# A change to a kernel

A Trainium2 kernel in raw Bass. Each change is traced through the code before it is run; then its result is given, and at the end why.

## The inputs

From the reference program:

~~~python
D_MODEL = 1024
BATCH = 1
SEQ = 256
DEPTH = 2
HEAD_DIM = 64
N_Q_A = 16
N_KV_A = 2
GROUP_A = N_Q_A // N_KV_A
WINDOW = 128
BLOCK = 128
N_H_B = 16
ROT_DIM = HEAD_DIM // 4
ROPE_THETA = 500000.0
D_FF = -(-8 * D_MODEL // (3 * 256)) * 256
N_MIXERS = 2
N_A = (DEPTH + 1) // 2
N_B = DEPTH // 2
QKV_A = (N_Q_A + 2 * N_KV_A) * HEAD_DIM
QKV_B = 3 * N_H_B * HEAD_DIM
EPS = 1e-6
DEPTH_2 = 1
D_MIX = D_MODEL
D_A = D_MIX // 2
D_B = D_MIX - D_A
N_HEADS_A = 8
HEAD_DIM_A = D_A // N_HEADS_A
N_GROUPS_B = 8
GROUP_DIM_B = D_B // N_GROUPS_B
CHUNK = 128
CONV_WIDTH = 31
D_IN = 2 * D_A + 2 * D_B
D_FF_2 = -(-8 * D_MODEL // (3 * 256)) * 256
N_MOD = 6
_drawn_inputs = setup_inputs
def setup_inputs(seed=0):
    out = dict(first_inputs(seed))
    for name, value in second_inputs(seed + 1).items():
        if name != "x":
            out[name + "_2"] = value
    return out
def setup_inputs(seed=0):
    import zlib
    import numpy as np
    out = dict(_drawn_inputs(seed))
    spreads = {}
    factors = {'ada_b': 3.793,
     'norm1_g': 4.121,
     'q_norm_a': 8.0,
     'k_norm_a': 8.0,
     'sinks_a': 6.178,
     'b_in_2': 6.057,
     'a_ln_g_2': 18.811,
     'a_ln_b_2': 43.473,
     'b_conv_b_2': 4.953,
     'b_gn_g_2': 7.866,
     'b_gn_b_2': 40.211,
     'out_norm_a_g_2': 3.547,
     'out_norm_b_g_2': 2.994,
     'a_spatial_b_2': 4.201,
     'norm2_g_2': 4.137,
     'ada_f_b_2': 2.717}
    for name, (base, spread) in spreads.items():
        noise = np.random.default_rng([zlib.crc32(name.encode()), seed]).standard_normal(out[name].shape)
        drawn = base * np.exp(spread * noise) if base else spread * noise
        out[name] = __import__('jax').numpy.asarray(drawn.astype(out[name].dtype))
    for name, factor in factors.items():
        out[name] = (out[name] * factor).astype(out[name].dtype)
    return out
~~~

## The kernel

This version passes the check below. Parts that the changes do not touch are left out, as marked.

~~~python
from contextlib import ExitStack
import numpy as np
import concourse.bass as bass
from concourse import mybir
F32 = mybir.dt.float32
F32R = mybir.dt.float32r
BF16 = mybir.dt.bfloat16
I32 = mybir.dt.int32
ALU = mybir.AluOpType
ACT = mybir.ActivationFunctionType
AX_X = mybir.AxisListType.X
P = 128
D = 1024
T = 256
KT = D // P
HD = 64
DFF = 2816
FT = DFF // P
# ... lines 19 to 25 stand in the diff
ROT = HD // 4
SCALE = HD ** -0.5
NEG = -1e30
UNITS = [("qkv_a", 5), ("wo_a", 4), ("gu0", 22), ("dn0", 11), ("qkv_b", 12), ("wo_b", 4), ("gu1", 22),
         ("dn1", 11), ("w_in", 8), ("w_out", 4), ("gu2", 22), ("dn2", 11)]
BANKS = [("qkv_a", 2), ("wo_a", 2), ("gu0", 11), ("dn0", 3), ("qkv_b", 6), ("wo_b", 2), ("gu1", 11),
         ("dn1", 3), ("w_in", 4), ("w_out", 2), ("gu2", 11), ("dn2", 3)]
def starts(counts):
    at, out = 0, {}
    for name, n in counts:
        out[name] = at
        at += n
    return out
# ... lines 39 to 49 stand in the diff
MODS_BY_OUT = [6, 18, 30]
MODS_BY_DOWN = [12, 24, 36]
QA_GROUPS = [[0], [1, 2, 3, 4], [5, 6, 7, 8]]
QA_ROWS = [8, 0, 1, 2, 3, 4, 5, 6, 7]
QA_PRODUCT = [0, 4, 5, 6, 7, 0, 1, 2, 3]
ROWS = [("ada_b", 96), ("ada_b_2", 48), ("ada_f_b", 16), ("norm2_g", 16), ("norm1_g_2", 8),
        ("norm2_g_2", 8), ("norm_f_g", 8), ("b_in_2", 16), ("b_conv_b_2", 4), ("b_gn_g_2", 4),
        ("b_gn_b_2", 4), ("out_norm_a_g_2", 4), ("out_norm_b_g_2", 4), ("gap", 20),
        ("norm1_g", 16), ("q_norm_a", 1), ("k_norm_a", 1), ("b_conv_w_2", 4 * CONV)]
COL = starts(ROWS)
N_ROWS = sum(n for _, n in ROWS)
# ... lines 61 to 81 left out
C_INVF, C_ROPE, C_KEEP, C_EPS, C_HALFPI, C_ONE = range(6)
# ... lines 83 to 90 left out
    for base in (0, HD):
# ... lines 92 to 101 left out
    for base in (0, HD):
# ... lines 103 to 125 left out
def build(nc, a, out):
    ctx = ExitStack()
    with ctx:
        def sb(name, shape, dt=F32, stack=ctx):
            return stack.enter_context(nc.sbuf_tensor(name, shape, dt))
        def ps(name, shape):
            return ctx.enter_context(nc.psum_tensor(name, shape, F32))
        def sem(name):
            return ctx.enter_context(nc.semaphore(name))
# ... lines 135 to 140 left out
        XH = sb("XH", [P, KT, T], F32R)
        XL = sb("XL", [P, KT, T], F32R)
        TMP = sb("TMP", [P, KT, T])
        CONST = sb("CONST", [P, K_W])
        VC = sb("VC", [P, N_ROWS])
        MOD = sb("MOD", [P, 160])
        COND = sb("COND", [P, 2 * KT])
        PART = sb("PART", [P, 16 * (40 - FOLDED)])
        COEF = sb("COEF", [P, KT])
        STD = sb("STD", [P, 2])
        RSTD = sb("RSTD", [P, 2])
# ... lines 152 to 158 left out
        with s1:
# ... lines 160 to 176 left out
            QRS = sb("QRS", [P, 3, 16], F32, s1)
# ... lines 178 to 181 left out
            SM = sb("SM", [P, 2, 6, 4], F32, s1)
# ... lines 183 to 194 left out
        s3 = ExitStack()
        with s3:
            Y0 = sb("Y0", [P, 4, CONV - 1 + T], F32, s3)
            CV = sb("CV", [P, 4, T], F32, s3)
            UG = sb("UG", [P, 4, T], F32, s3)
            VX = sb("VX", [P, 2, DA], F32, s3)
            WSP = sb("WSP", [P, 8, P], F32, s3)
            TRIL = sb("TRIL", [P, P], F32, s3)
            WT = sb("WT", [P, 8, P], F32, s3)
            BSB = sb("BSB", [P, 4, P], F32, s3)
            LNG = sb("LNG", [P, DA], F32, s3)
            LNB = sb("LNB", [P, DA], F32, s3)
            BV = sb("BV", [P, DA], F32, s3)
            SG = sb("SG", [P, 4, T], F32, s3)
            VN = sb("VN", [P, 2, DA], F32, s3)
# ... lines 210 to 215 stand in the diff
            UL = sb("UL", [P, KT, T + 2], F32R, s5)
        s4 = ExitStack()
        with s4:
            XO = sb("XO", [P, KT, T], F32, s4)
# ... lines 220 to 225 left out
        M = ps("M", [P, 8, T])
        AUX = ps("AUX", [P, 8, T])
        MB = M[:, :, :].rearrange("p (b h) t -> p b (h t)", h=2)
        AB4 = AUX[:, :, :].rearrange("p (b h) t -> p b (h t)", h=2)
# ... lines 230 to 237 stand in the diff
            return CONST[:, K0["cols"] + i:K0["cols"] + i + 1]
        def vc(name, i, n=1):
            return VC[:, COL[name] + i:COL[name] + i + n]
        def mod(layer, chunk, i, n=1):
            at = layer * 48 + chunk * 8 + i
            return MOD[:, at:at + n]
        IDENT, ROTM, BLK, ONES, TNEG, ONEG = (kc(n) for n in ("ident", "rot", "blk", "ones", "tneg", "oneg"))
        XTOK = TMP[:, :, :].rearrange("p (m a) t -> p m (a t)", m=2)
        landed = [sem(f"landed{i}") for i in range(4)]
        h_ready, l_ready, w_used, bank_done = sem("h_ready"), sem("l_ready"), sem("w_used"), sem("bank_done")
        a_landed = [sem(f"a_landed{i}") for i in range(2)]
        early_landed = [[sem(f"early_landed{i}_{h}") for h in range(2)] for i in range(len(EARLY))]
        a_chain, acc_red, mod_ready, acc_turned, part_ready = (sem(n) for n in ("a_chain", "acc_red", "mod_ready", "acc_turned", "part_ready"))
        x_ready, sq_ready, sq_sum, ssq_ready, std_ready = (sem(n) for n in ("x_ready", "sq_ready", "sq_sum", "ssq_ready", "std_ready"))
        rstd_ready, rstd_spread, coef_ready, t_ready = (sem(n) for n in ("rstd_ready", "rstd_spread", "coef_ready", "t_ready"))
        hh_ready, xin_ready = sem("hh_ready"), sem("xin_ready")
        uh_ready, ul_ready, rb_ready, bi_ready, first_scaled = (sem(n) for n in ("uh_ready", "ul_ready", "rb_ready", "bi_ready", "first_scaled"))
        silu_ready, midf_ready, midh_ready, mid_ready = (sem(n) for n in ("silu_ready", "midf_ready", "midh_ready", "mid_ready"))
        crows_in, const_in, early_rows_in, late_rows_in, x_in, pos_in, misc_in = (
            sem(n) for n in ("crows_in", "const_in", "early_rows_in", "late_rows_in", "x_in", "pos_in", "misc_in"))
        c_turned, cond_ready, rows_turned, vc_ready, x_turned = (sem(n) for n in ("c_turned", "cond_ready", "rows_turned", "vc_ready", "x_turned"))
        masks_ready, ang_v, ang_s, trig_ready, sink_ready, gain_ready = (
            sem(n) for n in ("masks_ready", "ang_v", "ang_s", "trig_ready", "sink_ready", "gain_ready"))
        qa_sq, qa_gain, qa_ssq, qa_std, qa_rs, qa_spread, qa_n, qa_rot, qa_c, qa_t2, qa_q, ks_t, ks_ready, v_turn, v_turned, va_ready = (
            sem(n) for n in ("qa_sq", "qa_gain", "qa_ssq", "qa_std", "qa_rs", "qa_spread", "qa_n", "qa_rot", "qa_c", "qa_t2", "qa_q", "ks_t", "ks_ready", "v_turn", "v_turned", "va_ready"))
        sa_s, sa_m, sa_mr, sa_nm, sa_d, sa_p, sa_e, sa_t, sa_r, sa_pn, sa_tr, sa_ptc, sa_o = (
            sem(n) for n in ("sa_s", "sa_m", "sa_mr", "sa_nm", "sa_d", "sa_p", "sa_e", "sa_t", "sa_r", "sa_pn", "sa_tr", "sa_ptc", "sa_o"))
        qb_ev, sb_z, sb_zp, sb_az, sb_ex, sb_ln, sb_sp, sb_e, sb_a, sb_o = (
# ... lines 266 to 274 stand in the diff
        def kp(w):
            return w.rearrange("(t p) n -> p t n", p=P)
        ada_src = [kp(a["ada_w"][0]), kp(a["ada_w"][1]), kp(a["ada_w_2"][0]), kp(a["ada_f_w"])]
        gate_src = [kp(a["w_gate"][0]), kp(a["w_gate"][1]), kp(a["w_ffn_in_2"][0])[:, :, 0:DFF]]
# ... lines 279 to 282 left out
        in_src, out_src = kp(a["w_in_2"][0]), kp(a["w_out_2"][0])
# ... lines 284 to 296 left out
        def load_rows(engine, tiles, loaded):
            for name, r, n, tile, at in row_pieces():
                if tile not in tiles:
                    continue
                src = a[name]
# ... lines 302 to 314 left out
        def _(sp):
# ... lines 316 to 327 left out
            def ada_block(b):
                ada_load(ada_src[b // 12], 512 * (b % 12), b)
# ... lines 330 to 334 left out
            def load_square(base, k, src, col, half=None):
                unit_free(base, k)
                s, t0 = slot(base, k), 4 * (k % 2 if half is None else half)
                for q in range(2):
                    sp.dma_start(RAW[:, s, 1024 * q:1024 * q + 1024].rearrange("p (t n) -> p t n", t=2),
                                 src[:, t0 + 2 * q:t0 + 2 * q + 2, col:col + 512]).then_inc(landed[s], 16)
            def load_gate_up(layer, base, k, col, i=0):
# ... lines 342 to 345 left out
                sp.dma_start(view[:, :, 256:512], up_src[layer][:, t0:t0 + 4, bass.ds(col, 256)]).then_inc(landed[s], 16)
            def load_down(layer, base, k, row, i=0):
# ... lines 348 to 350 left out
                for q in range(2):
                    sp.dma_start(RAW[:, s, 1024 * q:1024 * q + 1024].rearrange("p (t n) -> p t n", t=1),
                                 down_src[layer][:, bass.ds(rows[q], 1), :]).then_inc(landed[s], 16)
            def feed_forward(layer):
                base, (b0, steps) = U0[f"gu{layer}"], GU_BLOCKS[layer]
                def step(i, before, first):
                    b = b0 + before
                    for k in range(4):
                        load_gate_up(layer, base + 4 * before, k, i * 512 + (512 * before + 256 * (k // 2)), i)
# ... lines 360 to 369 stand in the diff
                for k in range(2):
                    load_down(layer, base, k, 2 * k)
                if 5 in steps:
                    ada_block(GU_BLOCKS[layer][0] + 5)
                with sp.Fori(0, 2) as i:
                    for k in range(2, 6):
                        load_down(layer, base, k, i * 8 + 2 * k, i)
                        if k % 2 == 1 and b0 is not None:
                            b = b0 + k // 4
# ... lines 379 to 401 left out
            for g in range(6):
                for k in range(2):
                    load_square(U0["qkv_b"], 2 * g + k, qkv_b_src, QKV_B_COLS[g])
                if g in (1, 4):
                    ada_block(QKV_B_BLOCKS[g // 3])
            for k in range(4):
                if k == 2:
                    ada_block(QKV_B_BLOCKS[2])
# ... lines 410 to 421 stand in the diff
                sp.dma_start(out[0, m * P:(m + 1) * P, :], OUT[:, m, :]).then_inc(o_stored, 16)
            sp.wait_ge(o_stored, 32)
        @block.gpsimd
        def _(pool):
# ... lines 426 to 430 left out
            def square_sum(n):
# ... lines 432 to 436 left out
                pool.tensor_tensor(SQS[:, :], TMP[:, 0, :], TMP[:, 1, :], ALU.add).then_inc(sq_sum, 1)
                for j in range(2, 4 if n in (0, 6) else KT):
                    pool.wait_ge(sq_ready, KT * n + j + 1)
                    pool.wait_ge(sq_sum, sums_added(n, j - 1))
                    pool.tensor_tensor(SQS[:, :], SQS[:, :], TMP[:, j, :], ALU.add).then_inc(sq_sum, 1)
# ... lines 442 to 444 left out
            pool.dma_start(WSP[:, :, :], a["a_spatial_w_2"][0].rearrange("h t s -> t h s")).then_inc(mx_in, 16)
            pool.dma_start(TRIL[:, :], a["tril"]).then_inc(mx_in, 16)
            for e in range(2):
                pool.dma_start(BSB[HD * e:HD * e + HD, :, :],
                               a["a_spatial_b_2"][0].rearrange("(j e) t -> e j t", e=2)[e].partition_broadcast(HD)).then_inc(mx_in, 16)
# ... lines 450 to 455 stand in the diff
        def _(act):
            act.dma_start(CONST[:, :], a["kept"]).then_inc(const_in, 16)
            act.dma_start(POSI[:, :], a["positions"][0].partition_broadcast(P)).then_inc(pos_in, 16)
            def high(base, k, i=0):
                s = slot(base, k)
                act.wait_ge(landed[s], landed_by(base, k, i))
                if base + k >= 4:
                    act.wait_ge(w_used, base + k - 3 + 4 * i)
                act.activation(WH[:, s, :], RAW[:, s, :], ACT.Copy).then_inc(h_ready, 1)
# ... lines 465 to 602 left out
            def sa_exp(b):
# ... lines 604 to 606 left out
                for e in range(2):
                    for blk, lo, hi in ((0, 0, P), (1, P, 3 * P)):
                        root = 4 * (b % 4) + 2 * blk + e
                        act.activation(PR[:, b % 2, e, lo:hi], MB[:, 2 - 2 * (b % 2) + e, lo:hi], ACT.Exp,
                                       scale=QRS[:, 1 + b // 4, root:root + 1],
                                       bias=SM[:, b % 2, 1, 2 * e + blk:2 * e + blk + 1],
# ... lines 613 to 615 left out
            def sa_divide(b):
                act.wait_ge(sa_r, b + 1)
                p = b % 2
                for e in range(2):
                    for blk, lo, hi in ((0, 0, P), (1, P, 3 * P)):
                        act.activation(PR[:, p, e, lo:hi], PR[:, p, e, lo:hi], ACT.Copy,
                                       scale=SM[:, p, 5, 2 * e + blk:2 * e + blk + 1]).then_inc(sa_pn, 1)
# ... lines 623 to 641 left out
            def qb_copy(g):
                if g % 3 < 2:
                    dst, at = (QB, KB)[g % 3], 4 * (g // 3)
                    for n in range(4):
# ... lines 646 to 651 left out
                        act.activation(dst[:, at + n, :], M[:, 4 * (g % 2) + n, :], ACT.Copy,
                                       scale=SCALE if g % 3 == 0 else 1.0).then_inc(qb_ev, 1)
# ... lines 654 to 702 left out
            sb_high(7)
            feed_forward(1)
            base = U0["w_in"]
            high(base, 0)
# ... lines 707 to 715 stand in the diff
                act.wait_ge(first_scaled, 13 + j)
                act.activation(SG[:, j, :], SG[:, j, :], ACT.Sigmoid, bias=BI[:, j:j + 1]).then_inc(mx_sg, 1)
            high(base, 5)
# ... lines 719 to 775 stand in the diff
                act.wait_ge(o_turned, q + 1)
                act.activation(OUT[:, q // 2, 512 * (q % 2):512 * (q % 2) + 512], MB[:, q, :], ACT.Copy).then_inc(o_copied, 1)
        @block.vector
        def _(dve):
            GAINS = [("norm1_g", 0), ("norm2_g", 0), ("norm1_g", 8), ("norm2_g", 8), ("norm1_g_2", 0),
                     ("norm2_g_2", 0), ("norm_f_g", 0)]
            def low(base, k, i=0):
                s = slot(base, k)
                dve.wait_ge(h_ready, base + k + 1 + 4 * i)
                dve.tensor_tensor(WL[:, s, :], RAW[:, s, :], WH[:, s, :], ALU.subtract).then_inc(l_ready, 1)
            def ada_sum(b, second, i=0, rows=range(KT)):
                for kt in rows:
                    w = EARLY[b if b < len(EARLY) else 0][:, kt, :]
                    scale = COND[:, KT * second + kt:KT * second + kt + 1]
                    if b < len(EARLY):
                        if kt % 4 == 0:
                            dve.wait_ge(early_landed[b][kt // 4], 16)
                    elif kt % 4 == 0:
                        dve.wait_ge(a_landed[kt // 4], 16 * (b + 1 - len(EARLY)) + 16 * i)
                    acc = ACC[:, acc_slot(b), :]
                    if kt == 0 and b > FOLDED:
                        dve.wait_ge(acc_turned, b - FOLDED + i)
                    elif kt == 0 and b >= len(EARLY):
                        dve.wait_ge(acc_red, b)
                    elif kt == 0 and b >= 2:
                        dve.wait_ge(acc_red, b - 1)
                    if kt == 0:
                        dve.tensor_scalar(acc, w, scale, None, ALU.mult).then_inc(a_chain, 1)
                    else:
                        dve.wait_ge(a_chain, 8 * b + kt + 8 * i)
                        dve.scalar_tensor_tensor(out=acc, in0=w, scalar=scale, in1=acc,
                                                 op0=ALU.mult, op1=ALU.add).then_inc(a_chain, 1)
                    if kt == KT - 1 and b >= FOLDED:
                        ada_part(b, i)
# ... lines 810 to 820 left out
            def fold_bias(f):
                b, n = FOLDS[f][0], len(FOLDS[f])
                dve.wait_ge(acc_red, FOLDED + f + 1)
                at = slice(4 * b, 4 * b + 4 * n)
                dve.tensor_tensor(MOD[:, at], ADP[:, 0:4 * n], VC[:, at], ALU.add).then_inc(mod_ready, n)
# ... lines 826 to 890 left out
            def feed_forward(layer, before):
                base, m0 = U0[f"gu{layer}"], FT * layer
                b0, steps = GU_BLOCKS[layer]
# ... lines 894 to 962 left out
                b0 = DN_BLOCKS[layer]
# ... lines 964 to 1011 left out
            for q, part in enumerate(two_pi_parts()):
                dve.wait_ge(ang_v, 4 + q)
                src, dst = (A0, A1) if q % 2 == 0 else (A1, A0)
# ... lines 1015 to 1200 left out
            for q in range(2):
                dve.tensor_tensor(BI[:, 2 * q:2 * q + 2], FIRST_BIAS[q], vc("b_in_2", 12 + 2 * q, 2), ALU.add).then_inc(bi_ready, 1)
            for n in range(4):
                dve.tensor_tensor(SG[:, n, :], FIRST[n][:, 0:T], RB[:, :], ALU.mult).then_inc(first_scaled, 1)
# ... lines 1205 to 1210 stand in the diff
                dve.wait_ge(mx_sg, j + 1)
# ... lines 1212 to 1229 stand in the diff
            dve.wait_ge(mx_y0, 4)
# ... lines 1231 to 1263 stand in the diff
            for m in range(2):
                dve.wait_ge(v_rs, m + 1)
                dve.scalar_tensor_tensor(out=VN[:, m, :], in0=VX[:, m, :], scalar=VST[:, m, 4:5], in1=LNG[:, :],
                                         op0=ALU.mult, op1=ALU.mult).then_inc(v_n, 1)
# ... lines 1268 to 1298 stand in the diff
                else:
                    dve.wait_ge(w_used, U0["w_out"] + 3)
                add_tile(2, 2, n, MODS_BY_OUT[2])
            def before_ffn_mix():
                coefficients(5)
                add_out("w_out", 2, 1)
# ... lines 1305 to 1308 left out
        def _(pe):
# ... lines 1310 to 1313 left out
            def unit(base, k, i, taus, kts, x_of, first, last, by_rows=None, between=None):
                s = slot(base, k)
                pe.wait_ge(l_ready, base + k + 1 + 4 * i)
                width = 2048 // len(kts)
                if by_rows is not None and not last:
                    for q, kt in enumerate(kts):
                        xh, xl = x_of(kt)
                        pe.wait_ge(hh_ready, KT * by_rows + kt + 1)
                        for n, (tau, col) in enumerate(taus):
                            cols = slice(q * width + col, q * width + col + P)
                            pe.matmul(M[:, tau, :], WH[:, s, cols], xh, start=first and q == 0 and tau % 2 == 0, stop=False,
                                      skip_group_check=True)
                            pe.matmul(M[:, tau, :], WL[:, s, cols], xh, start=False, stop=False, skip_group_check=True)
                        pe.wait_ge(xin_ready, KT * by_rows + kt + 1)
                        for n, (tau, col) in enumerate(taus):
                            cols = slice(q * width + col, q * width + col + P)
                            mm = pe.matmul(M[:, tau, :], WH[:, s, cols], xl, start=False, stop=False, skip_group_check=True)
                    mm.then_inc(w_used, 1)
                    return
                pairs = [(q, n) for n in range(len(taus)) for q in range(len(kts))]
                if by_rows is not None:
                    pairs = [(q, n) for q in range(len(kts)) for n in range(len(taus))]
                for at, (q, n) in enumerate(pairs):
                    if by_rows is not None and n == 0:
                        pe.wait_ge(xin_ready, KT * by_rows + kts[q] + 1)
                    tau, col = taus[n]
                    xh, xl = x_of(kts[q])
                    cols = slice(q * width + col, q * width + col + P)
                    ends = last and q == len(kts) - 1
                    mm = three(M[:, tau, :], WH[:, s, cols], WL[:, s, cols], xh, xl,
                               first and q == 0 and tau % 2 == 0, ends)
                    if at == len(pairs) - 1:
                        mm.then_inc(w_used, 1)
                    elif ends and tau % 2 == 1:
                        mm.then_inc(bank_done, 1)
                    if between is not None and q == len(kts) - 1 and n < len(taus) - 1:
                        between[n]()
            def operand(kt):
                return XH[:, kt, :], XL[:, kt, :]
            def group(base, g, st, i=0, fill=None):
                taus = [(4 * st + n, n * P) for n in range(4)]
# ... lines 1355 to 1432 left out
            def token_means(sums, squares, columns, first, last):
                n = columns.shape[1]
                for m in range(2):
                    mm = pe.matmul(sums[:, n * m:n * m + n], squares[:, m * P:(m + 1) * P], columns,
                                   start=first and m == 0, stop=last, skip_group_check=True)
                return mm
            def spread(out_ap, columns, at, step=1):
                for m in range(2):
                    col = columns[:, at + step * m:at + step * m + 1]
                    mm = pe.matmul(out_ap[:, m * P:(m + 1) * P], col.to_broadcast([P, out_ap.shape[0]]), IDENT,
                                   start=True, stop=True, skip_group_check=True)
                return mm
            def feed_forward(layer):
                base, m0 = U0[f"gu{layer}"], FT * layer
                b0, steps = GU_BLOCKS[layer]
# ... lines 1448 to 1558 left out
            unit(base, 3, 0, sets[1], range(0, 4), operand, True, False,
                 between=[lambda: None, lambda: [qa_mean(i) for i in range(1, 5)], lambda: qa_turn(1)])
            ada_reduce(5)
            unit(base, 4, 0, sets[1], range(4, 8), operand, False, True,
                 between=[lambda: qa_turn(2), lambda: qa_turn(3), lambda: qa_turn(4)])
# ... lines 1564 to 1585 left out
            def sa_rows(b):
# ... lines 1587 to 1595 left out
                for e in range(2):
                    mm = pe.matmul(outs[e][:, P:2 * P], VA[:, 1, kv], PT[:, b % 2, e, 2 * P:3 * P], start=False, stop=True,
                                   skip_group_check=True)
# ... lines 1599 to 1742 left out
            unit(U0["wo_b"], 2, 0, last_rows[0], range(4, 8), heads, False, True, by_rows=4)
            unit(U0["wo_b"], 3, 0, last_rows[1], range(4, 8), heads, False, True)
# ... lines 1745 to 1747 left out
            group(base, 1, 1, 0, 6)
            pe.wait_ge(mx_tril, 1)
            pe.wait_ge(mx_sg, 4)
            for h in range(8):
# ... lines 1752 to 1794 stand in the diff
                    mm = token_means(ON_SUMS[turn], TMP[:, 4 * (1 - turn) + j, :], ONES[:, 0:1], j == 0, j == 3)
                mm.then_inc(on_ssq, 1)
# ... lines 1797 to 1826 stand in the diff
                for j in range(KT):
                    if m == 0:
                        pe.wait_ge(xo_ready, j + 1)
                    mm = pe.transpose(M[:, 4 * m + j // 2, (j % 2) * P:(j % 2) * P + P], XO[:, j, m * P:(m + 1) * P], IDENT)
# ... lines 1831 to 1852 left out
~~~

## The check

Each version is built for the chip and then run in the instruction-level simulator with its race detector on. The run must end, and the outputs must be finite and agree with the reference within bounds. A version can fail by a data race, a semaphore race, a deadlock, NaN or inf, wrong values, a read of memory that it has not written, or a refusal by the build. The simulator fills memory that was never written with NaN and refuses most reads of bytes that still belong to an earlier tile. The race detector takes semaphore waits and drains, with what follows from them, as order. Queue order serves between TensorE's matmuls and transposes, except in the row-tile case below; on another engine it does not order a compute instruction's write after an earlier compute instruction's read, whatever the distance. It also counts as data races, when nothing orders them, two engines on one PSUM bank and 32-partition quadrant, reads included; two matmuls from different row tiles of one tiling mode into one bank and quadrant; and two Pool instructions in which different Q7 cores both read or both write the same 16 partitions, the cores being counted from each operand's start partition. A wait on an engine's compute instruction covers its earlier compute instructions. Most reads of SBUF or PSUM bytes last written under another tensor's name are refused, padding included.

## Change 1, to the kernel above

~~~diff
--- before.py
+++ after.py
@@ -19,7 +19,8 @@
 FG = FT // 2
 DA = 512
 CONV = 31
-PE_TAPS = 18
+PE_TAPS = 11
+DVE_TAPS = 15
 DIAGS = 8
 EPS = 1e-6
 THETA = 500000.0
@@ -39,11 +40,10 @@
 STICK_UNITS = [[9], [10], [11], [12], [], [13], [], [14], [], [15], [], [], [], [], [], []]
 U0 = starts(UNITS)
 BD = starts(BANKS)
-GU_BLOCKS = [(11, range(6)), (24, range(6)), (35, range(5))]
+GU_BLOCKS = [(11, range(6)), (24, range(6)), (34, range(6))]
 DN_BLOCKS = [17, 30, None]
 QKV_B_BLOCKS = [21, 22, 23]
 QKV_B_COLS = [0, 1024, 2048, 512, 1536, 2560]
-MIX_BLOCK = 34
 FOLDED = 10
 FOLDS = [range(b, min(b + 4, 40)) for b in range(FOLDED, 40, 4)]
 MODS_BY_NORM = [4, 10, 16, 22, 28, 34, 40]
@@ -210,6 +210,8 @@
             VST = sb("VST", [P, 2, 8], F32, s3)
             GSTD = sb("GSTD", [P, 16], F32, s3)
             GRS = sb("GRS", [P, 16], F32, s3)
+            PP = sb("PP", [P, 2, T], F32, s3)
+            CENT = sb("CENT", [P, P], F32, s3)
         s5 = ExitStack()
         with s5:
             UH = sb("UH", [P, KT, T + 2], F32R, s5)
@@ -230,8 +232,10 @@
         ADP = AUX[:, 6, 0:16]
         FIRST = [AB4[:, 1, 0:T + 2], AB4[:, 2, 0:T + 2], MB[:, 0, 0:T + 2], MB[:, 1, 0:T + 2]]
         FIRST_BIAS = [AB4[:, 1:3, T], MB[:, 0:2, T]]
-        ON_SUMS = [M[:, 1, 0:2], AUX[:, 5, 32:34]]
-        ON_SPREAD = [M[:, 0, :], AUX[:, 4, :]]
+        ON_SUMS = [AUX[:, 5, 32:34], AUX[:, 1, 0:2]]
+        ON_SPREAD = [AUX[:, 4, :], AUX[:, 0, :]]
+        GN_SPREAD = [AUX[:, q, :] for q in (6, 7, 4, 5)]
+        YA = VX[:, :, :].rearrange("p m d -> p (m d)").rearrange("p (j t) -> p j t", t=T)
         def kc(name, n=P):
             return CONST[:, K0[name]:K0[name] + n]
         def cc(i):
@@ -266,9 +270,10 @@
             sem(n) for n in ("qb_ev", "sb_z", "sb_zp", "sb_az", "sb_ex", "sb_ln", "sb_sp", "sb_e", "sb_a", "sb_o"))
         mx_in, mx_tril, mx_wt_t, mx_wt, mx_pad, mx_sg, mx_y0, cv_c, dg_ready, dg_used, cv_ready, ug_ready = (
             sem(n) for n in ("mx_in", "mx_tril", "mx_wt_t", "mx_wt", "mx_pad", "mx_sg", "mx_y0", "cv_c", "dg_ready", "dg_used", "cv_ready", "ug_ready"))
+        cent_ready, pool_product, pool_sum, gn_copied = (sem(n) for n in ("cent_ready", "pool_product", "pool_sum", "gn_copied"))
         v_x, v_g, v_mu, v_c, v_s2, v_sd, v_rs, v_n, v_b = (sem(n) for n in ("v_x", "v_g", "v_mu", "v_c", "v_s2", "v_sd", "v_rs", "v_n", "v_b"))
-        gn_mu, gn_c, gn_sq, gn_var, gn_std, gn_rs, gn_spread, gn_n, yb_ready = (
-            sem(n) for n in ("gn_mu", "gn_c", "gn_sq", "gn_var", "gn_std", "gn_rs", "gn_spread", "gn_n", "yb_ready"))
+        gn_c, gn_sq, gn_var, gn_std, gn_rs, gn_spread, gn_n, yb_ready = (
+            sem(n) for n in ("gn_c", "gn_sq", "gn_var", "gn_std", "gn_rs", "gn_spread", "gn_n", "yb_ready"))
         sp_done, ya_t, ya_ready = sem("sp_done"), sem("ya_t"), sem("ya_ready")
         on_sq, on_ssq, on_std, on_rs, on_spread, on_t = (sem(n) for n in ("on_sq", "on_ssq", "on_std", "on_rs", "on_spread", "on_t"))
         xo_ready, o_turned, o_copied, o_stored = (sem(n) for n in ("xo_ready", "o_turned", "o_copied", "o_stored"))
@@ -360,10 +365,11 @@
                         if k % 2 == 1:
                             col = i * 512 + 512 * (first % 12 + b - first)
                             ada_load(ada_src[first // 12], col, b, i, (k // 2,))
-                step(0, 0, b0)
-                before = 0 if layer == 2 else 1
-                with sp.Fori(1 - before, 5 - before) as i:
-                    step(i, before, b0 + 1)
+                peeled = 2 if layer == 2 else 1
+                for s in range(peeled):
+                    step(0, s, b0 + s)
+                with sp.Fori(peeled - 1, 4) as i:
+                    step(i, 1, b0 + peeled)
                 for k in range(2):
                     load_gate_up(layer, base + 20, k, 5 * 512)
                 base, b0 = U0[f"dn{layer}"], DN_BLOCKS[layer]
@@ -410,12 +416,10 @@
                 load_square(U0["wo_b"], k, wo_b_src, 512 * (k % 2), k // 2)
             feed_forward(1)
             for g in range(4):
-                if g == 3:
-                    ada_block(MIX_BLOCK)
                 for k in range(2):
                     load_square(U0["w_in"], 2 * g + k, in_src, IN_COLS[g])
             for k in range(4):
-                load_square(U0["w_out"], k, out_src, 512 * (k % 2), 1 - k // 2)
+                load_square(U0["w_out"], k, out_src, 512 * (k % 2), k // 2)
             feed_forward(2)
             for m in range(2):
                 sp.wait_ge(o_copied, 2 * m + 2)
@@ -450,6 +454,22 @@
             pool.dma_start(LNG[:, :], a["a_ln_g_2"][0].partition_broadcast(P)).then_inc(mx_in, 16)
             pool.dma_start(LNB[:, :], a["a_ln_b_2"][0].partition_broadcast(P)).then_inc(mx_in, 16)
             pool.dma_start(BV[:, :], a["b_in_2"][0, DA:2 * DA].partition_broadcast(P)).then_inc(mx_in, 16)
+            pool.wait_ge(mx_pad, 1)
+            pool.wait_ge(mx_y0, 4)
+            last_taps = range(PE_TAPS + DVE_TAPS, CONV)
+            for at, k in enumerate(last_taps):
+                for j in range(4):
+                    w = VC[:, COL["b_conv_w_2"] + 4 * k + j:COL["b_conv_w_2"] + 4 * k + j + 1]
+                    if at == 0:
+                        pool.tensor_scalar(TMP[:, j, :], Y0[:, j, k:k + T], w, None, ALU.mult).then_inc(pool_sum, 1)
+                        continue
+                    n = 4 * (at - 1) + j
+                    if n >= 2:
+                        pool.wait_ge(pool_sum, 4 + n - 1)
+                    pool.tensor_scalar(PP[:, n % 2, :], Y0[:, j, k:k + T], w, None, ALU.mult).then_inc(pool_product, 1)
+                    pool.wait_ge(pool_product, n + 1)
+                    pool.wait_ge(pool_sum, n + 1)
+                    pool.tensor_tensor(TMP[:, j, :], TMP[:, j, :], PP[:, n % 2, :], ALU.add).then_inc(pool_sum, 1)
             for n in range(5, 7):
                 square_sum(n)
         @block.scalar
@@ -707,9 +727,12 @@
             high(base, 1)
             norm(4, base)
             act.preload_act_table(ACT.Sigmoid)
-            def diagonal(k, slot_, i=0):
-                w = COL["b_conv_w_2"] + slot_ % 4
-                act.activation(WSP[:, slot_, :], IDENT, ACT.Copy, scale=VC[:, bass.ds(k * 4 + w, 1)]).then_inc(dg_ready, 1)
+            def diagonals(k):
+                for j in range(4):
+                    if k >= 2:
+                        act.wait_ge(dg_used, 4 * (k - 2) + j + 1)
+                    w = COL["b_conv_w_2"] + 4 * k + j
+                    act.activation(WSP[:, 4 * (k % 2) + j, :], CENT[:, :], ACT.Copy, scale=VC[:, w:w + 1]).then_inc(dg_ready, 1)
             high(base, 4)
             for j in range(4):
                 act.wait_ge(bi_ready, 8)
@@ -719,57 +742,65 @@
             act.wait_ge(mx_wt_t, 1)
             for q in range(2):
                 act.activation(WT[:, 4 * q:4 * q + 4, :], AB4[:, q, :].rearrange("p (h t) -> p h t", h=4), ACT.Copy).then_inc(mx_wt, 1)
-            for q in range(DIAGS):
-                diagonal(q // 4, q)
             high(base, 6)
             high(base, 7)
-            with act.Fori(1, PE_TAPS // 2) as i:
-                for q in range(DIAGS):
-                    act.wait_ge(dg_used, i * DIAGS + (q - DIAGS + 1))
-                    diagonal(i * 2 + q // 4, q)
-            act.preload_act_table(ACT.Sqrt)
-            for j in range(4):
-                act.wait_ge(gn_c, j + 1)
-                act.activation(TMP[:, 4 + j, :], CV[:, j, :], ACT.Square).then_inc(gn_sq, 1)
-            act.wait_ge(gn_var, 1)
-            act.activation(GSTD[:, :], AUX[:, 5, 0:16], ACT.Sqrt, bias=cc(C_EPS)).then_inc(gn_std, 1)
             act.preload_act_table(ACT.Gelu)
-            high(U0["w_out"], 0)
+            act.wait_ge(cent_ready, 1)
+            for k in range(2):
+                diagonals(k)
             for m in range(2):
                 act.wait_ge(v_x, m + 1)
                 act.activation(VN[:, m, :], VX[:, m, :], ACT.Gelu, accum_out=VST[:, m, 0:1]).then_inc(v_g, 1)
-            high(U0["w_out"], 1)
+            high(U0["w_out"], 0)
             for m in range(2):
                 act.wait_ge(v_c, m + 1)
                 act.activation(VN[:, m, :], VX[:, m, :], ACT.Square, accum_out=VST[:, m, 2:3]).then_inc(v_s2, 1)
             for m in range(2):
                 act.wait_ge(v_s2, m + 1)
                 act.activation(VST[:, m, 3:4], VST[:, m, 2:3], ACT.Sqrt, scale=1.0 / DA, bias=cc(C_EPS)).then_inc(v_sd, 1)
-            for j in range(4):
-                act.wait_ge(gn_n, j + 1)
-                act.activation(SG[:, j, :], CV[:, j, :], ACT.Silu, scale=vc("b_gn_g_2", j), bias=vc("b_gn_b_2", j)).then_inc(yb_ready, 1)
-            for j in range(4):
-                act.wait_ge(yb_ready, j + 1)
-                act.activation(TMP[:, 4 + j, :], SG[:, j, :], ACT.Square).then_inc(on_sq, 1)
+            act.preload_act_table(ACT.Gelu)
             for j in range(4):
                 wait_tile("w_in", 3, j, base + 7)
                 act.activation(UG[:, j, :], M[:, 4 + j, :], ACT.Gelu, bias=vc("b_in_2", j)).then_inc(ug_ready, 1)
-            def out_norm(turn):
-                q = 1 - turn
+            act.preload_act_table(ACT.Sqrt)
+            high(U0["w_out"], 1)
+            def squares(turn, rows, ready):
+                for j in range(4):
+                    act.wait_ge(ready, j + 1)
+                    act.activation(TMP[:, 4 * (1 - turn) + j, :], rows[:, j, :], ACT.Square).then_inc(on_sq, 1)
+            def out_root(turn):
                 act.wait_ge(on_ssq, turn + 1)
                 if turn == 1:
                     act.wait_ge(on_rs, 1)
                 act.activation(STD[:, :], ON_SUMS[turn], ACT.Sqrt, scale=float(D // DA), bias=cc(C_EPS)).then_inc(on_std, 1)
+            def out_highs(turn):
                 for j in range(4):
                     act.wait_ge(on_t, 4 * turn + j + 1)
-                    act.activation(XH[:, 4 * q + j, :], TMP[:, 4 * q + j, :], ACT.Copy).then_inc(hh_ready, 1)
-            out_norm(0)
+                    act.activation(XH[:, 4 * turn + j, :], TMP[:, 4 * (1 - turn) + j, :], ACT.Copy).then_inc(hh_ready, 1)
+            for k in range(2, 6):
+                diagonals(k)
+            squares(0, UG, ya_ready)
+            diagonals(6)
+            out_root(0)
+            diagonals(7)
+            diagonals(8)
+            out_highs(0)
+            diagonals(9)
+            diagonals(10)
             high(U0["w_out"], 2)
             high(U0["w_out"], 3)
             for j in range(4):
-                act.wait_ge(ya_ready, j + 1)
-                act.activation(TMP[:, j, :], UG[:, j, :], ACT.Square).then_inc(on_sq, 1)
-            out_norm(1)
+                act.wait_ge(gn_copied, j + 1)
+                act.activation(TMP[:, j, :], CV[:, j, :], ACT.Square).then_inc(gn_sq, 1)
+            act.wait_ge(gn_var, 1)
+            act.activation(GSTD[:, :], AUX[:, 5, 0:16], ACT.Sqrt, bias=cc(C_EPS)).then_inc(gn_std, 1)
+            act.preload_act_table(ACT.Silu)
+            for j in range(4):
+                act.wait_ge(gn_n, j + 1)
+                act.activation(SG[:, j, :], CV[:, j, :], ACT.Silu, scale=vc("b_gn_g_2", j), bias=vc("b_gn_b_2", j)).then_inc(yb_ready, 1)
+            squares(1, SG, yb_ready)
+            out_root(1)
+            out_highs(1)
             feed_forward(2)
             norm(6)
             for q in range(4):
@@ -1205,6 +1236,7 @@
             dve.wait_ge(mx_in, 112)
             dve.tensor_tensor(WSP[:, :, :], WSP[:, :, :], TRIL[:, :].unsqueeze(1).to_broadcast([P, 8, P]), ALU.mult).then_inc(mx_tril, 1)
             dve.memset(Y0[:, :, 0:CONV - 1], 0.0).then_inc(mx_pad, 1)
+            dve.tensor_tensor(CENT[:, :], IDENT, BLK, ALU.subtract).then_inc(cent_ready, 1)
             low(base, 4)
             low(base, 5)
             for j in range(4):
@@ -1212,18 +1244,13 @@
                 wait_tile("w_in", 1, j, base + 3)
                 dve.scalar_tensor_tensor(out=Y0[:, j, CONV - 1:], in0=M[:, 4 + j, :], scalar=vc("b_in_2", 8 + j), in1=SG[:, j, :],
                                          op0=ALU.add, op1=ALU.mult).then_inc(mx_y0, 1)
-            low(base, 6)
-            low(base, 7)
-            fold_bias(5)
             def tap(k, j):
-                at = bass.ds(k, T) if not isinstance(k, int) else slice(k, k + T)
-                w = COL["b_conv_w_2"] + j
-                return Y0[:, j, at], VC[:, bass.ds(k * 4 + w, 1)]
+                return Y0[:, j, k:k + T], vc("b_conv_w_2", 4 * k + j)
             def taps(lo, hi):
-                with dve.Fori(lo, hi) as k:
+                for k in range(lo, hi):
                     for j in range(4):
-                        src, w = tap(k, j)
-                        dve.wait_ge(cv_c, k * 4 + (j - 3 - 4 * PE_TAPS))
+                        src, w = tap(PE_TAPS + k, j)
+                        dve.wait_ge(cv_c, 4 * k + j - 3)
                         dve.scalar_tensor_tensor(out=CV[:, j, :], in0=src, scalar=w, in1=CV[:, j, :],
                                                  op0=ALU.mult, op1=ALU.add).then_inc(cv_c, 1)
             dve.wait_ge(mx_pad, 1)
@@ -1231,33 +1258,25 @@
             for j in range(4):
                 src, w = tap(PE_TAPS, j)
                 dve.tensor_scalar(CV[:, j, :], src, w, vc("b_conv_b_2", j), ALU.mult, ALU.add).then_inc(cv_c, 1)
-            taps(PE_TAPS + 1, CONV)
-            ada_sum(MIX_BLOCK, 1)
-            for j in range(4):
-                dve.wait_ge(dg_used, 4 * PE_TAPS - 2 + 2 * (j // 2))
-                dve.wait_ge(cv_c, 4 * (CONV - PE_TAPS))
-                dve.tensor_tensor(CV[:, j, :], CV[:, j, :], AUX[:, j, :], ALU.add).then_inc(cv_ready, 1)
-            for j in range(4):
-                dve.wait_ge(gn_mu, j // 2 + 1)
-                dve.tensor_tensor(CV[:, j, :], CV[:, j, :], AUX[:, j, :], ALU.subtract).then_inc(gn_c, 1)
-            low(U0["w_out"], 0)
+            taps(1, 3)
+            low(base, 6)
+            low(base, 7)
+            fold_bias(5)
+            taps(3, 4)
             for m in range(2):
                 if m == 0:
                     dve.wait_ge(bank_done, BD["w_in"] + 3)
                 else:
                     dve.wait_ge(w_used, base + 6)
                 dve.tensor_tensor(VX[:, m, :], MB[:, m, :], BV[:, :], ALU.add).then_inc(v_x, 1)
-            dve.wait_ge(gn_std, 1)
-            dve.reciprocal(GRS[:, :], GSTD[:, :]).then_inc(gn_rs, 1)
+            taps(4, 5)
             for m in range(2):
                 dve.wait_ge(v_g, m + 1)
                 dve.tensor_scalar(VST[:, m, 1:2], VST[:, m, 0:1], 1.0 / DA, None, ALU.mult).then_inc(v_mu, 1)
             for m in range(2):
                 dve.wait_ge(v_mu, m + 1)
                 dve.tensor_scalar(VX[:, m, :], VN[:, m, :], VST[:, m, 1:2], None, ALU.subtract).then_inc(v_c, 1)
-            for j in range(4):
-                dve.wait_ge(gn_spread, j // 2 + 1)
-                dve.tensor_tensor(CV[:, j, :], CV[:, j, :], AUX[:, j, :], ALU.mult).then_inc(gn_n, 1)
+            taps(5, 7)
             for m in range(2):
                 dve.wait_ge(v_sd, m + 1)
                 dve.reciprocal(VST[:, m, 4:5], VST[:, m, 3:4]).then_inc(v_rs, 1)
@@ -1268,31 +1287,51 @@
             for m in range(2):
                 dve.wait_ge(v_n, m + 1)
                 dve.tensor_tensor(VN[:, m, :], VN[:, m, :], LNB[:, :], ALU.add).then_inc(v_b, 1)
-            low(U0["w_out"], 1)
+            low(U0["w_out"], 0)
+            taps(7, 10)
+            for j in range(4):
+                dve.wait_ge(sp_done, j // 2 + 1)
+                bias = BSB[:, j, :].unsqueeze(1).to_broadcast([P, 2, P])
+                dve.tensor_tensor(YA[:, j, :].rearrange("p (c t) -> p c t", c=2), AUX[:, 4 + j, :].rearrange("p (c t) -> p c t", c=2),
+                                  bias, ALU.add).then_inc(ya_t, 1)
+            for j in range(4):
+                dve.wait_ge(ya_t, j + 1)
+                dve.wait_ge(ug_ready, j + 1)
+                dve.tensor_tensor(UG[:, j, :], YA[:, j, :], UG[:, j, :], ALU.mult).then_inc(ya_ready, 1)
+            taps(10, 13)
+            def out_recip(turn):
+                dve.wait_ge(on_std, turn + 1)
+                dve.reciprocal(RSTD[:, :], STD[:, :]).then_inc(on_rs, 1)
             def out_norm(turn, rows, name):
                 q = 1 - turn
-                dve.wait_ge(on_std, turn + 1)
-                dve.reciprocal(RSTD[:, :], STD[:, :]).then_inc(on_rs, 1)
                 dve.wait_ge(on_spread, turn + 1)
                 for j in range(4):
                     dve.scalar_tensor_tensor(out=TMP[:, 4 * q + j, :], in0=rows[:, j, :], scalar=vc(name, j), in1=ON_SPREAD[turn],
                                              op0=ALU.mult, op1=ALU.mult).then_inc(on_t, 1)
                 for j in range(4):
                     dve.wait_ge(hh_ready, KT * 7 + 4 * turn + j + 1)
-                    dve.tensor_tensor(XL[:, 4 * q + j, :], TMP[:, 4 * q + j, :], XH[:, 4 * q + j, :], ALU.subtract).then_inc(xin_ready, 1)
-            out_norm(0, SG, "out_norm_b_g_2")
+                    dve.tensor_tensor(XL[:, 4 * turn + j, :], TMP[:, 4 * q + j, :], XH[:, 4 * turn + j, :], ALU.subtract).then_inc(xin_ready, 1)
+            out_recip(0)
+            taps(13, DVE_TAPS)
+            low(U0["w_out"], 1)
+            out_norm(0, UG, "out_norm_a_g_2")
+            for j in range(4):
+                dve.wait_ge(cv_c, 4 * DVE_TAPS)
+                dve.wait_ge(pool_sum, 4 * (CONV - PE_TAPS - DVE_TAPS - 1) + j + 1)
+                dve.tensor_tensor(CV[:, j, :], CV[:, j, :], TMP[:, j, :], ALU.add).then_inc(cv_ready, 1)
             low(U0["w_out"], 2)
             for j in range(4):
-                dve.wait_ge(sp_done, j // 2 + 1)
-                bias = BSB[:, j, :].unsqueeze(1).to_broadcast([P, 2, P])
-                dve.tensor_tensor(TMP[:, j, :].rearrange("p (c t) -> p c t", c=2), AUX[:, j, :].rearrange("p (c t) -> p c t", c=2),
-                                  bias, ALU.add).then_inc(ya_t, 1)
+                dve.wait_ge(gn_c, j // 2 + 1)
+                dve.tensor_copy(CV[:, j, :], AUX[:, j, :]).then_inc(gn_copied, 1)
+            low(U0["w_out"], 3)
+            dve.wait_ge(gn_std, 1)
+            dve.reciprocal(GRS[:, :], GSTD[:, :]).then_inc(gn_rs, 1)
             for j in range(4):
-                dve.wait_ge(ya_t, j + 1)
-                dve.wait_ge(ug_ready, j + 1)
-                dve.tensor_tensor(UG[:, j, :], TMP[:, j, :], UG[:, j, :], ALU.mult).then_inc(ya_ready, 1)
-            low(U0["w_out"], 3)
-            out_norm(1, UG, "out_norm_a_g_2")
+                dve.wait_ge(gn_spread, j // 2 + 1)
+                dve.wait_ge(gn_copied, j + 1)
+                dve.tensor_tensor(CV[:, j, :], CV[:, j, :], GN_SPREAD[j], ALU.mult).then_inc(gn_n, 1)
+            out_recip(1)
+            out_norm(1, SG, "out_norm_b_g_2")
             for n in range(4):
                 if n < 2:
                     dve.wait_ge(bank_done, BD["w_out"] + 1)
@@ -1752,43 +1791,29 @@
                 mm = pe.transpose(AB4[:, h // 4, (h % 4) * P:(h % 4) * P + P], WSP[:, h, :], IDENT)
             mm.then_inc(mx_wt_t, 1)
             fold_reduce(5)
-            pe.wait_ge(mx_wt, 2)
-            pe.wait_ge(mx_pad, 1)
-            pe.wait_ge(mx_y0, 4)
-            def two_taps(i, k0, first, last):
-                for q in range(DIAGS):
-                    j, k = q % 4, q // 4
-                    pe.wait_ge(dg_ready, i * DIAGS + (4 * k0 + q + 1))
-                    rows = Y0[:, j, bass.ds(i * 2 + (k0 + k), T)] if not isinstance(i, int) else Y0[:, j, k0 + k:k0 + k + T]
-                    pe.matmul(AUX[:, j, :], WSP[:, q, :], rows, start=first and k == 0 and j % 2 == 0, stop=last and k == 1,
-                              skip_group_check=True).then_inc(dg_used, 1)
-            two_taps(0, 0, True, False)
-            with pe.Fori(1, PE_TAPS // 2 - 1) as i:
-                two_taps(i, 0, False, False)
-            two_taps(0, PE_TAPS - 2, False, True)
-            pe.wait_ge(mx_sg, 4)
             outs = [(MB[:, m, :], True) for m in range(2)]
             values(base, 4, range(0, 4), 0, 512, outs, True, False)
-            for j in range(4):
-                pe.wait_ge(cv_ready, 2 + 2 * (j // 2))
-                mm = pe.matmul(AUX[:, j, :], BLK, CV[:, j, :], start=True, stop=True, skip_group_check=True)
-                if j % 2 == 1:
-                    mm.then_inc(gn_mu, 1)
             values(base, 5, range(4, 8), 0, 512, outs, False, True)
-            for j in range(4):
-                pe.wait_ge(gn_sq, j + 1)
-                mm = token_means(AUX[:, 5, 4 * j:4 * j + 4], TMP[:, 4 + j, :], BLK[:, 0:P:HD], j == 0, True)
-            mm.then_inc(gn_var, 1)
             taus = [(4 + n, n * P) for n in range(4)]
+            pe.wait_ge(mx_y0, 4)
             unit(base, 6, 0, taus, range(0, 4), operand, True, False)
-            pe.wait_ge(gn_rs, 1)
-            pe.wait_ge(gn_c, 4)
+            unit(base, 7, 0, taus, range(4, 8), operand, False, True)
+            pe.wait_ge(mx_wt, 2)
+            pe.wait_ge(mod_ready, FOLDS[5][-1] + 1)
+            pe.wait_ge(v_b, 2)
             for j in range(4):
                 for e in range(2):
-                    mm = spread(AUX[HD * e:HD * e + HD, j, :], GRS, 4 * j + e, 2)
+                    h = 2 * j + e
+                    for c in range(2):
+                        mm = pe.matmul(AUX[HD * e:HD * e + HD, 4 + j, c * P:(c + 1) * P], VN[:, c, HD * h:HD * h + HD], WT[:, h, :],
+                                       start=True, stop=True, skip_group_check=True)
                 if j % 2 == 1:
-                    mm.then_inc(gn_spread, 1)
-            unit(base, 7, 0, taus, range(4, 8), operand, False, True)
+                    mm.then_inc(sp_done, 1)
+            def tap(k):
+                for j in range(4):
+                    pe.wait_ge(dg_ready, 4 * k + j + 1)
+                    pe.matmul(AUX[:, j, :], WSP[:, 4 * (k % 2) + j, :], Y0[:, j, k:k + T], start=k == 0 and j % 2 == 0, stop=False,
+                              skip_group_check=True).then_inc(dg_used, 1)
             def out_norm(turn):
                 for j in range(4):
                     pe.wait_ge(on_sq, 4 * turn + j + 1)
@@ -1797,30 +1822,43 @@
             def out_spread(turn):
                 pe.wait_ge(on_rs, turn + 1)
                 spread(ON_SPREAD[turn], RSTD, 0).then_inc(on_spread, 1)
-            pe.wait_ge(v_x, 2)
+            def group_sums():
+                for j in range(4):
+                    pe.wait_ge(gn_sq, j + 1)
+                    mm = token_means(AUX[:, 5, 4 * j:4 * j + 4], TMP[:, j, :], BLK[:, 0:P:HD], j == 0, True)
+                mm.then_inc(gn_var, 1)
+            def group_spread():
+                pe.wait_ge(gn_rs, 1)
+                for j in range(4):
+                    for e in range(2):
+                        mm = spread(GN_SPREAD[j][HD * e:HD * e + HD, :], GRS, 4 * j + e, 2)
+                    if j % 2 == 1:
+                        mm.then_inc(gn_spread, 1)
+            for k in range(6):
+                tap(k)
             out_norm(0)
-            pe.wait_ge(gn_n, 4)
-            pe.wait_ge(v_b, 2)
+            for k in range(6, 8):
+                tap(k)
+            out_spread(0)
+            for k in range(8, PE_TAPS):
+                tap(k)
             for j in range(4):
-                for e in range(2):
-                    h = 2 * j + e
-                    for c in range(2):
-                        mm = pe.matmul(AUX[HD * e:HD * e + HD, j, c * P:(c + 1) * P], VN[:, c, HD * h:HD * h + HD], WT[:, h, :],
-                                       start=True, stop=True, skip_group_check=True)
+                pe.wait_ge(cv_ready, j + 1)
+                mm = pe.matmul(AUX[:, j, :], CENT[:, :], CV[:, j, :], start=False, stop=True, skip_group_check=True)
                 if j % 2 == 1:
-                    mm.then_inc(sp_done, 1)
-                if j == 1:
-                    out_spread(0)
+                    mm.then_inc(gn_c, 1)
             base = U0["w_out"]
             sets = [[(n, n * P) for n in range(4)], [(4 + n, n * P) for n in range(4)]]
+            pe.wait_ge(v_x, 2)
             pe.wait_ge(xin_ready, KT * 7 + 4)
-            unit(base, 0, 0, sets[0], range(4, 8), operand, True, False)
-            out_norm(1)
+            unit(base, 0, 0, sets[0], range(0, 4), operand, True, False, between=[lambda: None, group_sums, lambda: None])
+            group_spread()
             pe.wait_ge(ug_ready, 4)
-            unit(base, 1, 0, sets[1], range(4, 8), operand, True, False, between=[lambda: out_spread(1), lambda: None, lambda: None])
+            unit(base, 1, 0, sets[1], range(0, 4), operand, True, False, between=[lambda: None, lambda: None, lambda: out_norm(1)])
+            out_spread(1)
             pe.wait_ge(xin_ready, KT * 8)
-            unit(base, 2, 0, sets[0], range(0, 4), operand, False, True)
-            unit(base, 3, 0, sets[1], range(0, 4), operand, False, True)
+            unit(base, 2, 0, sets[0], range(4, 8), operand, False, True)
+            unit(base, 3, 0, sets[1], range(4, 8), operand, False, True)
             feed_forward(2)
             norm(6)
             for m in range(2):
~~~

### Trace

1. The diff, hunk by hunk.
 - Constants: PE_TAPS 18→11, new DVE_TAPS 15, GU_BLOCKS[2] = (34, range(6)), no MIX_BLOCK.
 - Buffers: PP [P,2,T] and CENT [P,P] join s3.
 - PSUM views: ON_SUMS and ON_SPREAD move to AUX banks 2 and 0. GN_SPREAD is AUX 6,7,4,5. YA is a view of VX.
 - Semaphores: cent_ready, pool_product, pool_sum and gn_copied arrive; gn_mu goes.
 - SP: layer 2 peels two steps, the ada block in w_in goes, and w_out takes rows 0-3 first.
 - Pool: taps 26..30 into TMP 0..3.
 - ACT, DVE, PE: the mixer is reordered, diagonals are made from CENT, and the a branch is normed first.

2. Ada loads of layer 2. Peeled `step(0, 0, 34)` takes column 512·10 of ada_src[2]. `step(0, 1, 35)` takes 512·11. The loop i=1..3 has b=35, first=36, so col = 512i − 512 = 0, 512, 1024 of ada_src[3], the slices of blocks 36, 37, 38. `if 5 in steps` adds block 39. Gate columns: i·512+512 gives steps 2, 3, 4, so all 20 units plus the last two are loaded. Layers 0 and 1 keep Fori(0,4) with before=1. The DVE and PE bodies of feed_forward are left out. They read `b0, steps`, and layers 0 and 1 already use range(6). Block 34 is first needed for MODS_BY_DOWN[2] = 36; norm 5 needs 34 blocks, which fold 5 (30..33) completes.

3. Tap coverage. PE does 0..10. DVE does `tap(PE_TAPS + k, j)`, k=0..14, so 11..25. Pool does 26..30. That makes 31, each once, with the bias once in CV. On cv_c, k=1, j=0 waits 1 and k=14, j=3 waits 56, the write of tap k−1. The end is 60 = 4·DVE_TAPS, as waited.

4. Pool chain. Could PP be overwritten while it is being read? Product n waits pool_sum ≥ n+3; add n−2 ends at 4+(n−2)+1 = n+3. Right. Add n waits pool_product n+1 and pool_sum n+1: for n=0 that is the first TMP write, for n=4 add 0 gives 5, for n=15 add 11 gives 16. DVE waits 17+j, and add 12+j ends at 17+j. Every operand starts at partition 0, so each core stays on its own partitions, and none is in PSUM.

5. Are TMP 0..3 free for Pool? It waits `mx_y0, 4`, which stands behind wait_tile on w_in unit 3, so PE has consumed the normalised operands made from TMP. Later ACT writes TMP[:, j] only after gn_copied j+1, which follows all the DVE additions reading TMP. squares(1) writes them after yb_ready, hence after gn_n, gn_spread and gn_var, so PE has read them. Rows 4..7 belong to turn 0 alone, and DVE rewrites them after on_spread.

6. Does the algebra survive? WSP[p,m] = CENT[p,m]·w[p], so the matmul gives CENTᵀ(w·Y0), the centred tap. The last matmul adds CENTᵀ·CV with start=False. BLK was the mean operator in the removed gn_mu product, so IDENT−BLK centres the whole sum. DVE copies it to CV, and GN_SPREAD scales it. Start is set at k=0 for j=0 and 2, once per bank; j=1 and 3 find clear bits and overwrite, which is the idiom of the Trainium skill's PSUM page.

7. WSP slots. Diagonals 0 and 1 follow mx_wt_t, so PE has finished transposing the old WSP. Diagonal k waits dg_used 4(k−2)+j+1: k=2, j=0 gives 1; k=10, j=3 gives 36, tap 8. PE waits dg_ready 4k+j+1. CENT is written by DVE before cent_ready; PE's direct read comes behind cv_ready.

8. AUX banks 0 and 1. The WT transposes there are read by ACT, and PE waits `mx_wt, 2` before any tap. gn_c rises at j=1 while PE goes on to AUX 2, another bank than the one DVE reads. ON_SUMS[1] in AUX 1 is written after on_sq 5, behind yb_ready, gn_n and gn_copied. ACT reads it, on_rs 2 follows, then PE writes AUX 0.

9. AUX banks 2 and 3. ADP sits in bank 3. PE waits `mod_ready, FOLDS[5][-1] + 1` = 34 before the spatial products, so DVE's bias read is over. DVE reads AUX 4..7 into YA. Could out_norm(0) hit bank 2 during that? Its first matmul waits on_sq 1, behind ya_ready 1, and DVE issued all four ya_t first. ACT reads the sums before on_std, so out_spread(0) is clear. group_sums waits gn_sq, later than DVE's read of AUX 4. group_spread waits gn_rs, after ACT's Sqrt. It fills bank 3, signals, then bank 2, while DVE reads bank 3. Clean.

10. M banks. `values` follows mx_sg 4, kept before the WT transposes. Unit 6 waits `mx_y0, 4`. w_out unit 0 waits v_x 2 and unit 1 waits ug_ready 4. bank_done: values 5 remains the third of w_in, matching BD+3.

11. YA over VX: shape 2·512 = 4·256. VX is last read as VX by DVE before v_n; v_b waits it, PE waits v_b, and DVE waits sp_done. ACT's Square read comes before v_sd, which DVE waits. Reading YA uses the same tensor's name. Its tensor_tensor has one PSUM input.

12. s3 and s5 reuse space. UH+UL are 16512 B; Y0, CV, UG and VX come to 16864 B, so PP and CENT lie past them. What s1 held there belongs to attention, long before norm 4. Later UH/XO writes come behind Pool's Y0 reads, through DVE's pool_sum waits and gn_copied. s3 grows by 2560 B; the total is not formable.

13. Deadlock walk. DVE: taps 1-2, low 6 and 7 (ACT high 7 needs w_used B+4, met), fold_bias(5), v_x. ACT: diagonals 0-1, Gelu, high w_out 0 (B+5, values 4), squares, Sqrt. DVE reaches v_b, PE the spatial products, and UG follows unit 7. Diagonals 2-5 need taps 0-3. PE runs taps 0-5, then out_norm(0), fed by ya_ready. Diagonals 7 and 8 need taps 5 and 6. PE's out_spread(0) after tap 7 needs on_rs, which DVE gives after tap group 10-12. out_highs(0) gets on_t because low w_out 1 was ready. Diagonals 9 and 10 need taps 7 and 8, already fed. High 2 precedes DVE low 2; high 3 precedes gn_copied's consumer. PE unit 0 needs xin 60 and l_ready of w_out 0; group_sums inside it needs gn_sq, which does not need unit 0. Unit 1 holds out_norm(1), fed through group_spread issued before it. No cycle.

14. Row order. Turn 0 writes XH/XL 0..3 from UG with out_norm_a, and w_out units 0 and 1 load rows k//2 = 0 with range(0,4). Turn 1 gives 4..7. Old XH readers (unit 7) precede out_spread(0) on PE. hh_ready and xin_ready counts remain 56+4·turn+j+1. RSTD is rewritten after DVE waited on_spread 1, and STD after on_rs 1.

15. Weighing. No printed line yields a fault. The riskiest new access is Pool's write and DVE's read of TMP 0..3, closed by `mx_y0, 4` before and pool_sum 17+j after. The residual risk lies in the omitted feed_forward bodies handling block 34. The forecast is a pass.

Verdict before the run: it passes the check (chance of passing: 82 in 100).

### Result

The version passed the check.

## Why change 1 passed

A near version failed with a data race:

~~~text
PsumBankConflict: PSUM bank conflict (core 0): Activation READ(AUX) and the earlier DVE READ(AUX) both use PSUM bank 4, partitions 0-31, and nothing orders them: the earlier instruction is DVE instruction #977 and engine Activation is only synchronized with DVE instructions through #972.
Prior Instruction I-4919 : DVE TensorCopy wait:S[gn_c]>=1 out=[dt.float32@CV_set+256:[[1024, 128], [1, 256]]] in=[dt.float32@AUX_set+256:[[2048, 128], [1, 256]]]  update:S[gn_copied]++1
Current Instruction I-2427 : ACT Activation wait:S[gn_c]>=1 out=[dt.float32@TMP_set:[[2048, 128], [1, 256]]] in=[dt.float32@AUX_set:[[2048, 128], [1, 256]], 0, 1, 0] func=ActivationFunctionType.Square  update:S[gn_sq]++1
~~~

From that version to this one:

~~~diff
--- before.py
+++ after.py
@@ -791,6 +791,6 @@
             high(U0["w_out"], 3)
             for j in range(4):
-                act.wait_ge(gn_c, j // 2 + 1)
-                act.activation(TMP[:, j, :], AUX[:, j, :], ACT.Square).then_inc(gn_sq, 1)
+                act.wait_ge(gn_copied, j + 1)
+                act.activation(TMP[:, j, :], CV[:, j, :], ACT.Square).then_inc(gn_sq, 1)
             act.wait_ge(gn_var, 1)
             act.activation(GSTD[:, :], AUX[:, 5, 0:16], ACT.Sqrt, bias=cc(C_EPS)).then_inc(gn_std, 1)
~~~

The place most easily broken is the handover of the centred convolution in AUX 0..3. PE finishes AUX rows 0 and 1 together and raises `gn_c`. DVE then runs `dve.tensor_copy(CV[:, j, :], AUX[:, j, :])`, and ACT needs the same values for its squares.

In this version ACT does not read the centred rows from PSUM. Its later read in that bank, `ON_SUMS[1]` in AUX row 1, comes behind the copies. For the squares it waits `act.wait_ge(gn_copied, j + 1)` and squares `CV[:, j, :]` in SBUF, so DVE is the only reader of the centred values in PSUM.

The near version had ACT wait `gn_c, j // 2 + 1` and square `AUX[:, j, :]`. DVE's copies waited on the same count, so nothing ordered the two engines. The message names the pair: I-2427, the ACT read of AUX row 0, and I-4919, the DVE read of row 1. Both lie in PSUM bank 4, the first of AUX when M fills banks 0 to 3. ACT was synchronized with DVE only through #972, and the copy is #977.

The deciding rule is the check's: two engines on one bank and quadrant conflict, reads included. The Trainium skill's PSUM page measures the same for a ScalarE read with a VectorE read on trn2. The differing lines both order ACT behind each copy and move its read out of PSUM. The chip itself was not run.

The trace in hindsight. Step 5 quotes the deciding wait, "only after gn_copied j+1", but uses it for TMP. Step 8 checks PE against DVE on the centred rows, then ACT's read of the sums in AUX 1. No step says that ACT and DVE could both read the centred AUX rows, or that squaring CV removes this. The last step ranks TMP 0..3 as riskiest, so the real risk was closed only in part.

Steps 2, 5 and 12 rest on left-out lines: the `feed_forward` bodies, `wait_tile`, and the s1 buffers that s3 reuses. The pass settles block 34's new place and the space total that could not be formed, for the simulator and the build.

To carry over. When a change lets a second engine use a matmul result that another engine copies out of PSUM, check whether both read the bank on the same semaphore count. Two reads by ACT and DVE in one bank and quadrant need an order, or the second can read the SBUF copy, itself ordered behind that copy.
